# A change to a kernel

A Trainium2 kernel in raw Bass for eight cores. Each change is traced through the code before it is run; then its result is given, and at the end why.

## The inputs

From the reference program:

~~~python
D_MODEL = 2048
BATCH = 4
SEQ = 2048
DEPTH = 1
N_HEADS = 16
HEAD_DIM = 128
N_KV_GROUPS = 4
HEADS_PER_GROUP = N_HEADS // N_KV_GROUPS
ATTN_WIDTH = N_HEADS * HEAD_DIM
KV_WIDTH = N_KV_GROUPS * HEAD_DIM
CMP_BLOCK = 32
CMP_STRIDE = 16
CMP_HIDDEN = 256
SEL_BLOCK = 64
SEL_TOP_N = 8
SEL_QUERY_CHUNK = 64
WINDOW = 512
WIN_QBLOCK = 128
SCALE = HEAD_DIM ** -0.5
CONV_WIDTH = D_MODEL
CONV_K = 3
N_BRANCHES = 2
RMS_EPS = 1e-6
NEG_INF = -1e30
FORCED_SCORE = 1e4
IN_SPLIT_SIZES = (ATTN_WIDTH,
                  KV_WIDTH, KV_WIDTH,
                  KV_WIDTH, KV_WIDTH,
                  KV_WIDTH, KV_WIDTH,
                  3 * N_HEADS,
                  ATTN_WIDTH,
                  CONV_WIDTH, CONV_WIDTH, CONV_WIDTH,
                  CONV_WIDTH,
                  N_BRANCHES * D_MODEL)
N_IN = sum(IN_SPLIT_SIZES)
def setup_inputs(seed: int = 0) -> dict:
    key = jax.random.key(seed)
    ks = jax.random.split(key, 17)
    f32 = jnp.float32
    L = DEPTH
    nrm = lambda k, shape, fan: jax.random.normal(k, shape, f32) * (fan ** -0.5)
    return {
        "x": jax.random.normal(ks[0], (BATCH, SEQ, D_MODEL), f32),
        "norm_g": 1.0 + 0.02 * jax.random.normal(ks[1], (L, D_MODEL), f32),
        "w_in": nrm(ks[2], (L, D_MODEL, N_IN), D_MODEL),
        "b_in": 0.02 * jax.random.normal(ks[3], (L, N_IN), f32),
        "cmp_pe_k": 0.1 * jax.random.normal(ks[4], (L, CMP_BLOCK, HEAD_DIM), f32),
        "cmp_w1_k": nrm(ks[5], (L, CMP_BLOCK * HEAD_DIM, CMP_HIDDEN), CMP_BLOCK * HEAD_DIM),
        "cmp_w2_k": nrm(ks[6], (L, CMP_HIDDEN, HEAD_DIM), CMP_HIDDEN),
        "cmp_pe_v": 0.1 * jax.random.normal(ks[7], (L, CMP_BLOCK, HEAD_DIM), f32),
        "cmp_w1_v": nrm(ks[8], (L, CMP_BLOCK * HEAD_DIM, CMP_HIDDEN), CMP_BLOCK * HEAD_DIM),
        "cmp_w2_v": nrm(ks[9], (L, CMP_HIDDEN, HEAD_DIM), CMP_HIDDEN),
        "conv_w": nrm(ks[10], (L, CONV_K, CONV_WIDTH), CONV_K),
        "conv_b": 0.02 * jax.random.normal(ks[11], (L, CONV_WIDTH), f32),
        "p_attn": nrm(ks[12], (L, ATTN_WIDTH, D_MODEL), ATTN_WIDTH),
        "p_conv": nrm(ks[13], (L, CONV_WIDTH, D_MODEL), CONV_WIDTH),
        "w_o": nrm(ks[14], (L, D_MODEL, D_MODEL), D_MODEL),
        "final_g": 1.0 + 0.02 * jax.random.normal(ks[15], (D_MODEL,), f32),
    }
~~~

## The kernel

This version passes the check below. Parts that the changes do not touch are left out, as marked.

~~~python
import contextlib
import itertools
from collections import namedtuple
import numpy as np
import concourse.bass as bass
import concourse.mybir as mybir
from concourse.bass_utils import run_bass_kernel_spmd
F32 = mybir.dt.float32
BF16 = mybir.dt.bfloat16
AF = mybir.ActivationFunctionType
ALU = mybir.AluOpType
AX = mybir.AxisListType
D = 2048
S = 2048
OWN = 1024
N_IN = 19504
SCALE = 128 ** -0.5
NEG = -30000.0
EPS = 1e-6
OFF = dict(q=0, kc=2048, vc=2560, ks=3072, vs=3584, kw=4096, vw=4608, gn=5120, za=5168,
           u=7216, cc=9264, cb=11312, zc=13360, gm0=15408, gm1=17456)
FMSEG = [("q", 16), ("kc", 4), ("vc", 4), ("ks", 4), ("kw", 4), ("za", 16), ("u", 16), ("cc", 16),
         ("cb", 16), ("zc", 16), ("gm0", 16), ("gm1", 16)]
FMB = {}
_t = 0
for _n, _c in FMSEG:
    FMB[_n] = _t
    _t += _c
NFM = _t
CA_NG = NFM
CA_CW = CA_NG + 16
CA_CB = CA_CW + 48
CA_KV = CA_CB + 16
CA_CV = CA_KV + 16
CA_HV = CA_CV + 1
CA_PEK = CA_HV + 1
CA_PEV = CA_PEK + 32
CA_BGN = CA_PEV + 32
CA_N = CA_BGN + 48
PASS = 2.0 ** 127
LAST_SUMS = (3, 0, 1024), (6, 1024, 1792), (7, 1792, 2048)
PANEL_EX, PANEL_POST, PANEL_LAST = 2, 4, 6
FILL_BANKS = (2, 7)
CONV_EARLY = 2
X_BEHIND = {4: 0, 8: 3}
FIRST_PANELS = 4
Panel = namedtuple("Panel", "src slot after")
Chunk = namedtuple("Chunk", "seg panel col bank tile ci t0 n eng")
def plan_panels(w_in, p_attn, p_conv, w_o, w1k, w1v):
    all_ch = [(0, 512), (0, 512), (4, 512), (4, 512)]
    own_ch = [(0, 512), (512, 512)]
    conv_ch = [(0, 390), (3, 390), (6, 260)]
    panels, chunks, fills = [], [], []
    x_banks, gate_banks, own_banks = (itertools.cycle(b) for b in ((0, 1, 2, 3), (4, 5, 6), (1, 2, 3, 4, 5, 6, 0, 7)))
    value_banks, late_banks = itertools.cycle((3, 4, 5, 6)), itertools.cycle((7, 5, 6, 0, 1, 2, 3, 4))
    fill_bank = itertools.cycle(FILL_BANKS)
    def chunk(k, seg, rows, eng, bank):
        for tile, ci, t0, n in rows:
            col = {"ks": 0, "kw": 128}.get(seg, tile % 2 * 128 if n in (390, 260, 512) else 0)
            chunks.append(Chunk(seg, k, col, next(bank), tile, ci, t0, n, eng))
    def panel(src, slot, after=None):
        panels.append(Panel(src, slot, after))
        return len(panels) - 1
    def win(seg, pi, ncols=256, width=256):
        return w_in[:, OFF[seg] + pi * width:OFF[seg] + pi * width + ncols]
    def tiles(pi, chs):
        return [(pi * 2 + ct, ci, t0, n) for ct in range(2) for ci, (t0, n) in enumerate(chs)]
    for ci in (0, 2):
        for pi in range(4):
            seg = ("kc", "vc")[pi // 2]
            k = panel([win(seg, pi % 2)], (0, 1, PANEL_EX, PANEL_EX + 1)[pi]) if ci == 0 else pi
            for cj in (ci, ci + 1):
                for ct in range(2):
                    chunk(k, seg, [(pi % 2 * 2 + ct, cj) + all_ch[cj]], "act", x_banks)
    for half in range(4):
        seg, src = (("w1k", w1k), ("w1v", w1v))[half // 2]
        k = panel([src[half % 2 * 2048:(half % 2 + 1) * 2048, :]], (0, 1, PANEL_EX, PANEL_EX + 1)[half])
        chunk(k, seg, [(half % 2, 0, 0, 0)], None, itertools.repeat(None))
    def group(g, bank, value_bank):
        for pi in (2 * g, 2 * g + 1):
            chunk(panel([win("q", pi)], pi % 2), "q", tiles(pi, own_ch), "act", bank)
        k = panel([win("ks", g, 128, 128), win("kw", g, 128, 128)], 0)
        for seg in ("ks", "kw"):
            chunk(k, seg, [(g, ci, t0, n) for ci, (t0, n) in enumerate(all_ch)], "act", bank)
        k = panel([win("vs", g, 128, 128), win("vw", g, 128, 128)], 1)
        chunk(k, "vv", [(tt, g, 0, 256) for tt in range(16)], "dve", value_bank)
    chunk(panel([win("gn", 0, 48)], 1), "gn", [(2 * qt + 1, 0, 0, 48) for qt in range(8)], "dve", gate_banks)
    group(0, own_banks, value_banks)
    for g in (1, 2, 3):
        lo = len(chunks)
        group(g, fill_bank, fill_bank)
        fills.append(range(lo, len(chunks)))
    lo = len(chunks)
    for pi in range(CONV_EARLY):
        for j, seg in enumerate(("u", "cc", "cb")):
            chunk(panel([win(seg, pi)], (pi + j) % 2), seg, tiles(pi, own_ch if seg == "cb" else conv_ch),
                  "act" if seg == "u" else "dve", fill_bank)
    fills.append(range(lo, len(chunks)))
    turn = itertools.cycle([0, PANEL_POST, 1, PANEL_POST + 1])
    for pi in range(8):
        chunk(panel([win("za", pi)], next(turn), ("u", 0, 2) if pi == 1 else ("za", 0, 0)), "za", tiles(pi, own_ch), "act", late_banks)
    for pi in range(CONV_EARLY):
        chunk(panel([win("zc", pi)], next(turn)), "zc", tiles(pi, own_ch), "act", late_banks)
    for pi in range(CONV_EARLY, 8):
        chunk(panel([win("u", pi)], next(turn)), "u", tiles(pi, conv_ch), "act", late_banks)
        chunk(panel([win("cc", pi)], next(turn)), "cc", tiles(pi, conv_ch), "dve", late_banks)
        chunk(panel([win("cb", pi)], next(turn)), "cb", tiles(pi, own_ch), "dve", late_banks)
        chunk(panel([win("zc", pi)], next(turn)), "zc", tiles(pi, own_ch), "act", late_banks)
    for pi in range(8):
        cs = slice(pi * 256, pi * 256 + 256)
        chunk(panel([win("gm0", pi)], next(turn)), "gm0", tiles(pi, own_ch), "act", late_banks)
        chunk(panel([win("gm1", pi)], next(turn)), "gm1", tiles(pi, own_ch), "act", late_banks)
        chunk(panel([p_conv[:, cs]], next(turn)), "pc", tiles(pi, own_ch), "dve", late_banks)
        chunk(panel([p_attn[:, cs]], next(turn)), "pa", tiles(pi, own_ch), "dve", late_banks)
    cols = [w_o[:, pi * 256:(pi + 1) * 256] for pi in range(8)]
    for pi in range(4):
        chunk(panel([cols[pi]], next(turn)), "wo", [(qt, pi, qt * 128, 256) for qt in range(8)], "dve", late_banks)
    in_place = [panel([cols[4 + j]], PANEL_LAST + j, ("pa", 15, 1)) for j in range(3)] + [panel([cols[7]], next(turn))]
    for qt in range(8):
        for j, k in enumerate(in_place):
            chunk(k, "wo", [(qt, 4 + j, qt * 128, 256)], "dve", late_banks)
    index = {(c.seg, c.tile, c.ci): i for i, c in enumerate(chunks)}
    first, last, loads, after = [], [], [], []
    for k, p in enumerate(panels):
        used = [i for i, c in enumerate(chunks) if c.panel == k]
        first.append(used[0])
        last.append(used[-1])
        before = [j for j in range(k) if panels[j].slot == p.slot]
        loads.append(sum((2 if j >= FIRST_PANELS else 1) * len(panels[j].src) for j in before + [k]))
        after.append(last[before[-1]] if before else index.get(p.after))
    return panels, chunks, index, first, loads, after, fills
def fill_plan(chunks, fill, weights):
    plan = [[] for _ in weights]
    upto = list(itertools.accumulate(weights))
    unit = upto[-1] / sum(chunks[i].n for i in fill)
    at, s = 0, 0
    for i in fill:
        lo = 0
        for kc in range(16):
            while s + 1 < len(plan) and (at + chunks[i].n * (kc + 0.5) / 16) * unit > upto[s]:
                if kc > lo:
                    plan[s].append((i, lo, kc))
                    lo = kc
                s += 1
        plan[s].append((i, lo, 16))
        at += chunks[i].n
    return plan
def build_program():
    nc = bass.Bass("TRN2", target_bir_lowering=False)
    dt_in = lambda n, s: nc.dram_tensor(n, s, F32, kind="ExternalInput").ap()
# ... lines 151 to 163 left out
    seld = nc.dram_tensor("sel", [2, 2, 16 * 128], BF16, kind="Internal").ap()
    outd = nc.dram_tensor("out", [OWN, D], F32, kind="ExternalOutput").ap()
    panels, chunks, index, first, loads, after, fills = plan_panels(w_in, p_attn, p_conv, w_o, w1k, w1v)
    of_seg = lambda *segs: [i for i, c in enumerate(chunks) if c.seg in segs]
    mm_at = [i + 1 for i in range(len(chunks))]
    ea_at = list(itertools.accumulate(c.eng == "act" for c in chunks))
    ed_at = list(itertools.accumulate(c.eng == "dve" for c in chunks))
    with contextlib.ExitStack() as st:
        T = lambda name, shape, dt: st.enter_context(nc.sbuf_tensor("sb_" + name, shape, dt))
        sem = lambda name: st.enter_context(nc.semaphore(name))
        hT = T("hT", [128, 33024], BF16)
        R3 = T("R3", [128, 16384], BF16)
        KV = T("KV", [128, 32896], BF16)
# ... lines 177 to 199 left out
        psb = [st.enter_context(nc.psum_tensor("psum%d" % i, [128, 512], F32)) for i in range(8)]
# ... lines 201 to 237 left out
        assert PANEL_EX == 2
        d_pan = [sem("d_pan%d" % i) for i in range(len(pan))]
        d_half = [sem("d_half%d" % k) for k in range(FIRST_PANELS)]
        d_fg, d_out = sem("d_fg"), sem("d_out")
        d_res = [sem("d_res%d" % q) for q in range(8)]
        s_sq, s_rms, s_rstd, s_xn, s_tr, s_hn, s_init, s_halo, s_id = (
            sem("s_" + n) for n in ("sq", "rms", "rstd", "xn", "tr", "hn", "init", "halo", "id"))
        s_mm, s_ea, s_ed = sem("s_mm"), sem("s_ea"), sem("s_ed")
        s_warm = sem("s_warm")
        s_hb, s_hid, s_w2, s_cb = sem("s_hb"), sem("s_hid"), sem("s_w2"), sem("s_cb")
        s_gs = sem("s_gs")
        s_sc, s_sa, s_cut, s_pv, s_cch = (sem("s_" + n) for n in ("sc", "sa", "cut", "pv", "cch"))
        s_fs, s_fw = sem("s_fs"), sem("s_fw")
        s_msk, d_sel, d_turn = sem("s_msk"), sem("d_sel"), sem("d_turn")
        d_keep = [sem("d_keep%d" % i) for i in range(2)]
        s_za, s_cv, s_my = sem("s_za"), sem("s_cv"), sem("s_my")
        s_fsq, s_frs, s_fsc = sem("s_fsq"), sem("s_frs"), sem("s_fsc")
        s_lg, s_ls = sem("s_lg"), sem("s_ls")
        order = [8 * a + 2 * c + b for a in range(2) for b in range(2) for c in range(4)]
        def bias_col(seg, t):
            return cA[:, FMB[seg] + t:FMB[seg] + t + 1]
        def quad(a, ci):
            return a.rearrange("p (s two t) -> p s two t", two=2, t=128)[:, ci // 2 * 4:ci // 2 * 4 + 4, ci % 2, :]
        def smv(par, br, k):
            return sm[:, par, br, 4 * k:4 * k + 4]
        def unit_items(u):
            ql = 2 * (u % 8) + 1
            near = [0, 1] if ql == 1 else [0, 3, 1, 2] if ql == 3 else [ql - 4, ql - 3, ql, ql - 2, ql - 1]
            return [(2, kt) for kt in near] + [(1, ql)] + [(1, kt) for kt in range(ql)]
        n_items = [len(unit_items(u)) for u in range(32)]
        item0 = [0] + list(itertools.accumulate(n_items))
        items = [(u, j) for u in range(32) for j in range(n_items[u])]
        win_n = [sum(br == 2 for br, kt in unit_items(u)) for u in range(32)]
        win_end = [item0[u] + win_n[u] for u in range(32)]
        group0 = [item0[8 * g] for g in range(5)]
        weight = [2.0, 2.0, 1.5, 1.0, 1.0, 1.0, 1.0, 1.0]
        plans = [fill_plan(chunks, fills[g], [weight[u % 8] for u, j in items[group0[g]:group0[g + 1] - 6]])
                 for g in range(4)]
        def selects(u):
            return u < 32 and u % 8 >= 2
        def edge(it):
            u, j = items[it]
            ql = 2 * (u % 8) + 1
            br, kt = unit_items(u)[j]
            return "lo" if kt == ql else "hi" if br == 2 and kt == ql - 4 else None
        def masked(it):
            u, j = items[it]
            br, kt = unit_items(u)[j]
            return br == 1 and selects(u) and kt != 2 * (u % 8) + 1
        chosen = [u for u in range(32) if selects(u)]
        msk_at = list(itertools.accumulate(masked(it) for it in range(len(items))))
        def cmp_at(u, j):
            return u < 31 and j == ((0 if n_items[u] == 8 else 1) if selects(u + 1) else n_items[u] - 4)
        def cmp_values_at(u, j):
            return u < 31 and j == ((2 if n_items[u] == 8 else 3) if selects(u + 1) else n_items[u] - 2)
        def filling(u, j):
            plan = plans[u // 8]
            s = item0[u] + j - group0[u // 8]
            return plan[s] if s < len(plan) else []
        def filled(u, j):
            return [i for i, lo, hi in filling(u, j) if hi == 16]
        conv_from = [it for it, (u, j) in enumerate(items) for i in filled(u, j) if chunks[i].seg == "cc" and chunks[i].ci == 2]
        assert all(b - a > 5 for a, b in zip(conv_from, conv_from[1:]))
        ring = [("cs", 0), ("c0", 0), ("c1", 0), ("item", 0), ("item", 1)]
        for it, (u, j) in enumerate(items):
            ring += [("item", it + 2)] * (it + 2 < len(items))
            ring += [("cs", u + 1)] * cmp_at(u, j)
            ring += [("c0", u + 1)] * cmp_values_at(u, j)
# ... lines 306 to 308 left out
        cuts = [("cs", 0)] + [("item", it) for it in range(2) if edge(it)]
        for it, (u, j) in enumerate(items):
            cuts += [("item", it + 2)] * (it + 2 < len(items) and edge(it + 2) is not None)
            cuts += [("cs", u + 1)] * cmp_at(u, j)
        cut_at = {key: n + 1 for n, key in enumerate(cuts)}
        chain0 = [0] + list(itertools.accumulate(11 if selects(u) else 4 for u in range(32)))
        FN = 8
        cv_at, cv_n = {}, 0
        for c in chunks:
            steps = [(c.tile, k) for k in range(6)] if c.seg == "cc" and c.ci == 2 else []
            steps += [("z", c.tile, c.ci)] * (c.seg == "zc")
            for key in steps:
                cv_n += 1
                cv_at[key] = cv_n
        def pe_program(pe):
            def mm(out, lhsT, rhs, start, stop):
                return pe.matmul(out, lhsT=lhsT, rhs=rhs, start=start, stop=stop, skip_group_check=True)
            def transposes(tt):
                pe.wait_ge(s_xn, tt + 1)
                for half in range(2):
                    j = 2 * tt + half
                    if j >= 4:
                        pe.wait_ge(s_hn, j - 3)
                    pv = psb[4 + j % 4][:].bitcast(BF16)
                    for k8 in range(8):
                        kc = half * 8 + k8
                        t = pe.transpose(out=pv[:, k8 * 128:(k8 + 1) * 128], in_=xn[tt % 2][:, kc * 128:(kc + 1) * 128],
                                         identity=ident[:])
                    t.then_inc(s_tr, 1)
            def bank_free(i):
                used = [j for j in range(i) if chunks[j].bank == chunks[i].bank and chunks[j].eng]
                if used and chunks[used[-1]].eng == "act":
                    pe.wait_ge(s_ea, ea_at[used[-1]])
                elif used:
                    pe.wait_ge(s_ed, ed_at[used[-1]])
            def panel_ready(i):
                k = chunks[i].panel
                if first[k] == i:
                    if k < FIRST_PANELS:
                        pe.wait_ge(d_half[k], 16)
                    pe.wait_ge(d_pan[panels[k].slot], 16 * loads[k])
            def all_cols(c, kc):
                return (hown if c.ci % 2 else hctx)[:, kc, c.t0:c.t0 + 4, 2 * (c.ci % 2):2 * (c.ci % 2) + 128]
            def own_cols(c, kc):
                return hown[:, kc, 4 * c.ci:4 * c.ci + 4, 2:130]
            def halo_cols(c, kc):
                return hown[:, kc, c.t0:c.t0 + c.n // 130, :]
            def position(tt, kc):
                return hown[:, kc, tt // 2, 2:130] if tt % 2 else hctx[:, kc, tt // 2, :]
            def feature_chunk(i, cols, lo=0, hi=16):
                c = chunks[i]
                w = pan[panels[c.panel].slot]
                if lo == 0:
                    panel_ready(i)
                    bank_free(i)
                for kc in range(lo, hi):
                    rhs = cols(c, kc)
                    out = psb[c.bank][:, 0:c.n]
                    if c.seg not in ("pa", "pc"):
                        out = out.rearrange("p (s w) -> p s w", s=rhs.shape[1])
                    t = mm(out, w[:, kc, c.col:c.col + 128], rhs, kc == 0, kc == 15)
                if hi == 16:
                    t.then_inc(s_mm, 1)
            def token_chunk(i, rows, lo=0, hi=16):
                c = chunks[i]
                w = pan[panels[c.panel].slot]
                if lo == 0:
                    panel_ready(i)
                    bank_free(i)
                for kc in range(lo, hi):
                    t = mm(psb[c.bank][:, 0:c.n], rows(c.tile, kc), w[:, kc, 0:c.n], kc == 0, kc == 15)
                if hi == 16:
                    t.then_inc(s_mm, 1)
            def compress(seg, src, bank, pe_off):
                lo = index[seg, 0, 0]
                pe.wait_ge(s_ea, ea_at[index["kc" if seg == "w1k" else "vc", 3, 3]])
                for half in range(2):
                    panel_ready(lo + half)
                    w = pan[panels[chunks[lo + half].panel].slot]
                    for il in range(16):
                        i = half * 16 + il
                        for hc in range(2):
                            mm(psb[bank + 2][:, hc:hc + 1], w[:, il, hc * 128:(hc + 1) * 128],
                               peT[:, pe_off + i:pe_off + i + 1], i == 0 and hc == 0, i == 31)
                            t = mm(psb[bank + hc][:, 0:508].rearrange("p (g n) -> p g n", g=4),
                                   w[:, il, hc * 128:(hc + 1) * 128],
                                   src[:, i % 16, :, i // 16:i // 16 + 127], i == 0, i == 31)
                    t.then_inc(s_mm, 1)
            def compressed_keys():
                for hc in range(2):
                    pe.wait_ge(s_hid, hc + 1)
                    t = mm(psb[0][:, 0:508].rearrange("p (g n) -> p g n", g=4), w2[:, hc, :], hid[:, :, hc, :],
                           hc == 0, hc == 1)
                t.then_inc(s_w2, 1)
            def compressed_values():
                for hc in range(2):
                    pe.wait_ge(s_hid, 2 + hc + 1)
                    for g in range(4):
                        t = mm(psb[7][0:127, g * 128:(g + 1) * 128], hid[:, g, hc, :], w2[:, 2 + hc, :],
                               hc == 0 and g == 0, hc == 1)
                t.then_inc(s_w2, 1)
            pe.wait_ge(s_id, 2)
            for tt in range(4):
                transposes(tt)
            later = {1: (4, 5, 6, 7), 9: (8,), 10: (9,), 11: (10,), 12: (11,), 13: (12,), 14: (13,), 15: (14,), 17: (15,)}
            for n, i in enumerate(of_seg("kc", "vc")):
                pe.wait_ge(s_hn, 8 * chunks[i].ci + 8)
                feature_chunk(i, all_cols)
                for tt in later.get(n, ()):
                    transposes(tt)
            pe.wait_ge(d_pe, 16)
            pe.wait_ge(d_w2, 16)
            pe.wait_ge(s_hn, 32)
            compress("w1k", kcR, 4, 0)
            compress("w1v", vcR, 1, 32)
            compressed_keys()
            for i in of_seg("gn"):
                token_chunk(i, position)
            compressed_values()
            for n, i in enumerate([i for i in of_seg("q", "ks", "kw") if i < fills[0][0]]):
                if n == 6:
                    pe.wait_ge(s_cb, 2)
                feature_chunk(i, own_cols if chunks[i].seg == "q" else all_cols)
            def fill(u, j):
                for i, lo, hi in filling(u, j):
                    seg = chunks[i].seg
                    if seg == "vv":
                        token_chunk(i, position, lo, hi)
                    else:
                        feature_chunk(i, {"q": own_cols, "cb": own_cols, "u": halo_cols, "cc": halo_cols}.get(seg, all_cols),
                                      lo, hi)
            def ring_bank(key):
                n = ring_no[key]
                if n >= 2:
                    pe.wait_ge(s_sa, n - 1)
                return psb[n % 2]
            def cmp_scores(u):
                g, qt = divmod(u, 8)
                if qt == 0 and g:
                    pe.wait_ge(s_ea, ea_at[fills[g - 1][-1]])
                    pe.wait_ge(s_ed, ed_at[fills[g - 1][-1]])
                ps = ring_bank(("cs", u))[0:127, 0:512].rearrange("p (h q) -> p h q", h=4)
                mm(ps, kcbT[:, g, :], qT[:, 4 * g:4 * g + 4, qt * 128:(qt + 1) * 128], True, True).then_inc(s_sc, 1)
            def cmp_values(u, k, heads):
                pe.wait_ge(s_cut, cut_at["cs", u])
                ps = ring_bank((k, u))
                for n, h in enumerate(heads):
                    t = mm(ps[:, n * 161:(n + 1) * 161], ex[0:127, u % 2, h * 128:(h + 1) * 128], vcb[0:127, u // 8, :],
                           True, True)
                t.then_inc(s_sc, 1)
            def score(it):
                u, j = items[it]
                g, qt = divmod(u, 8)
                br, kt = unit_items(u)[j]
                ps = ring_bank(("item", it))[:, 0:512].rearrange("p (h q) -> p h q", h=4)
                rq = qT[:, 4 * g:4 * g + 4, qt * 128:(qt + 1) * 128]
                mm(ps, (kTb if br == 1 else kwT)[:, g, kt * 128:(kt + 1) * 128], rq, True, True).then_inc(s_sc, 1)
            def values(it):
                u, j = items[it]
                br, kt = unit_items(u)[j]
                if edge(it):
                    pe.wait_ge(s_cut, cut_at["item", it])
                elif masked(it):
                    pe.wait_ge(s_msk, msk_at[it])
                else:
                    pe.wait_ge(s_sa, sa_at["item", it])
                a = j == 0 if br == 2 else it == win_end[u]
                z = it == win_end[u] - 1 if br == 2 else j == n_items[u] - 1
                if a and u:
                    pe.wait_ge(s_fs if br == 1 else s_fw, FN * u)
                for h in range(4):
                    b = (3 if br == 1 else 5) + h // 2
                    t = mm(psb[b][:, (h % 2) * 129:(h % 2) * 129 + 129], pT[it % 3][:, h * 128:(h + 1) * 128],
                           vals[:, u // 8, br - 1, kt, :], a and h % 2 == 0, z)
                t.then_inc(s_pv, 1)
            for tt in range(16):
                if tt == 2:
                    pe.wait_ge(s_ea, ea_at[index["kw", 0, 3]])
                    cmp_scores(0)
                if tt == 8:
                    cmp_values(0, "c0", (0, 1, 2))
                    cmp_values(0, "c1", (3,))
                if tt >= 14:
                    score(tt - 14)
                token_chunk(index["vv", tt, 0], position)
            pe.wait_ge(s_halo, 1)
            pe.wait_ge(s_ed, ed_at[index["vv", 15, 0]])
            for it, (u, j) in enumerate(items):
                if it + 2 < len(items):
                    score(it + 2)
                if cmp_at(u, j):
                    cmp_scores(u + 1)
                if cmp_values_at(u, j):
                    cmp_values(u + 1, "c0", (0, 1, 2))
                fill(u, j)
                if cmp_values_at(u, j):
                    cmp_values(u + 1, "c1", (3,))
                values(it)
            for n, i in enumerate(of_seg("za")):
                if n == 1:
                    pe.wait_ge(s_fw, FN * 32)
                if n == 3:
                    pe.wait_ge(s_sa, len(ring))
                if n == 6:
                    pe.wait_ge(s_fs, FN * 32)
                feature_chunk(i, own_cols)
            for i in [i for i in of_seg("u", "cc", "cb", "zc") if i > fills[3][-1]]:
                feature_chunk(i, halo_cols if chunks[i].seg in ("u", "cc") else own_cols)
            for i in of_seg("gm0", "gm1", "pc", "pa"):
                if i == index["pc", 0, 0]:
                    pe.wait_ge(s_cv, cv_n)
                if i == index["pa", 0, 0]:
                    pe.wait_ge(s_za, 32)
                mixed = dict(pa=oT, pc=ycT).get(chunks[i].seg)
                feature_chunk(i, own_cols if mixed is None else lambda c, kc: mixed[:, kc, c.t0:c.t0 + 512])
            for i in of_seg("wo"):
                rows = lambda qt, kc: yT[:, kc, qt * 128:(qt + 1) * 128]
                if i == index["wo", 0, 0]:
                    pe.wait_ge(s_my, 28)
                    token_chunk(i, rows, 0, 14)
                    pe.wait_ge(s_my, 32)
                    token_chunk(i, rows, 14, 16)
                else:
                    token_chunk(i, rows)
        def act_program(act):
            def stat_ops(tt):
                act.wait_ge(d_x[tt % 4], 16 * (tt // 4 + 1))
                if tt:
                    act.wait_ge(s_sq, tt)
                act.activation(out=sq, in_=xb[tt % 4], func=AF.Square, accum_out=stat[:, tt:tt + 1]).then_inc(s_sq, 1)
                act.wait_ge(s_sq, tt + 1)
                act.activation(out=stat[:, 16 + tt:17 + tt], in_=stat[:, tt:tt + 1], func=AF.Sqrt, scale=1.0 / D,
                               bias=EPS).then_inc(s_rms, 1)
# ... lines 542 to 545 left out
            def evac(i, out, func, bias):
                c = chunks[i]
                act.wait_ge(s_mm, mm_at[i])
                return act.activation(out=out, in_=psb[c.bank][:, 0:c.n], func=func, bias=bias)
            def keys(i):
                c = chunks[i]
                act.wait_ge(s_mm, mm_at[i])
                act.activation(out=quad((kTb if c.seg == "ks" else kwT)[:, c.tile, :], c.ci),
                               in_=psb[c.bank][:, 0:512].rearrange("p (s t) -> p s t", s=4), func=AF.Identity,
                               bias=bias_col(c.seg, c.tile)).then_inc(s_ea, 1)
            def queries(i):
                c = chunks[i]
                evac(i, qT[:, c.tile, c.t0:c.t0 + 512], AF.Identity, bias_col("q", c.tile)).then_inc(s_ea, 1)
            def conv_u(i):
                c = chunks[i]
                if c.tile >= 2:
                    act.wait_ge(s_cv, cv_at[c.tile - 2, 5])
                evac(i, ub[c.tile % 2][:, c.t0 * 130:c.t0 * 130 + c.n], AF.Identity, bias_col("u", c.tile)).then_inc(s_ea, 1)
            def by_phase(i):
                c = chunks[i]
                dst = kcR if c.seg == "kc" else vcR
                by_n = dst[:, :, c.tile, :].rearrange("p r (s two n) -> p r s two n", two=2, n=8)
                act.wait_ge(s_mm, mm_at[i])
                act.activation(out=by_n[:, :, c.t0:c.t0 + 4, c.ci % 2, :],
                               in_=psb[c.bank][:, 0:512].rearrange("p (s n r) -> p r s n", s=4, r=16), func=AF.Identity,
                               bias=bias_col(c.seg, c.tile)).then_inc(s_ea, 1)
            def hidden(seg, n):
                bank = (4, 1)[n]
                act.wait_ge(s_hb, n + 1)
                act.wait_ge(s_mm, mm_at[index[seg, 1, 0]])
                if n:
                    act.wait_ge(s_w2, 1)
                for hc in range(2):
                    act.activation(out=hid[:, :, hc, :], in_=psb[bank + hc][:, 0:508].rearrange("p (g n) -> p g n", g=4),
                                   func=AF.Silu, bias=hb[:, hc:hc + 1]).then_inc(s_hid, 1)
# ... lines 581 to 586 left out
            hidden("w1v", 1)
            act.wait_ge(s_ed, ed_at[index["gn", 15, 0]])
            act.activation(out=gsig[:], in_=gsig[:], func=AF.Sigmoid).then_inc(s_gs, 1)
            for i in of_seg("q", "ks", "kw"):
                if i < fills[0][0]:
                    (queries if chunks[i].seg == "q" else keys)(i)
            def cmp_copy(u, k, h0, hn):
                n = ring_no[k, u]
                if u:
                    act.wait_ge(s_cch, chain0[u])
                if u >= 2:
                    act.wait_ge(s_fs, FN * (u - 1))
                act.wait_ge(s_sc, n + 1)
                act.activation(out=oc[:, u % 2, h0:h0 + hn, :],
                               in_=psb[n % 2][:, 0:161 * hn].rearrange("p (h c) -> p h c", h=hn),
                               func=AF.Identity).then_inc(s_sa, 1)
            def cmp_exp(u):
                n = ring_no["cs", u]
                act.wait_ge(s_sc, n + 1)
                act.activation(out=ex[0:127, u % 2, :], in_=psb[n % 2][0:127, 0:512], func=AF.Exp,
                               bias=cA[0:127, CA_CV:CA_CV + 1], scale=SCALE).then_inc(s_sa, 1)
            def item_exp(it):
                n = ring_no["item", it]
                u, j = items[it]
                act.wait_ge(s_sc, n + 1)
                if it >= 3:
                    act.wait_ge(s_pv, it - 2)
                if unit_items(u)[j][1] == 0:
                    act.activation(out=pT[it % 3][:], in_=psb[n % 2][:, 0:512], func=AF.Exp,
                                   bias=cA[:, CA_KV:CA_KV + 1], scale=SCALE).then_inc(s_sa, 1)
                else:
                    act.activation(out=pT[it % 3][:], in_=psb[n % 2][:, 0:512], func=AF.Exp, scale=SCALE).then_inc(s_sa, 1)
            cmp_exp(0)
            cmp_copy(0, "c0", 0, 3)
            cmp_copy(0, "c1", 3, 1)
            item_exp(0)
            item_exp(1)
            for it, (u, j) in enumerate(items):
                if it + 2 < len(items):
                    item_exp(it + 2)
                if cmp_at(u, j):
                    cmp_exp(u + 1)
                if cmp_values_at(u, j):
                    cmp_copy(u + 1, "c0", 0, 3)
                for i in filled(u, j):
                    if chunks[i].seg == "q":
                        queries(i)
                    elif chunks[i].seg in ("ks", "kw"):
                        keys(i)
                    elif chunks[i].seg == "u":
                        conv_u(i)
                if cmp_values_at(u, j):
                    cmp_copy(u + 1, "c1", 3, 1)
            for n, i in enumerate(of_seg("za")):
                if n >= 2:
                    act.wait_ge(s_za, n - 1)
                evac(i, pT[n % 2][:], AF.Silu, bias_col("za", chunks[i].tile)).then_inc(s_ea, 1)
            for i in of_seg("u", "zc"):
                c = chunks[i]
                if c.seg == "u":
                    if i > fills[3][-1]:
                        conv_u(i)
                else:
                    if c.tile:
                        act.wait_ge(s_cv, cv_at["z", c.tile - 1, c.ci])
                    evac(i, zs[c.ci], AF.Silu, bias_col("zc", c.tile)).then_inc(s_ea, 1)
            act.wait_ge(s_cv, cv_n)
            for i in of_seg("gm0", "gm1"):
                c = chunks[i]
                if c.tile >= 2:
                    act.wait_ge(s_my, 2 * (c.tile - 2) + c.ci + 1)
                evac(i, (g0 if c.seg == "gm0" else g1)[:, c.tile % 2, c.ci, :], AF.Sigmoid,
                     bias_col(c.seg, c.tile)).then_inc(s_ea, 1)
            for qt in range(7):
                for half in range(2):
                    f = 4 * qt + 2 * half
                    act.wait_ge(s_ed, ed_at[index["wo", qt, 4 * half + 3]])
                    if f:
                        act.wait_ge(s_fsq, f)
                    act.activation(out=wk[:, 0:1024], in_=resid[:, qt, half * 1024:half * 1024 + 1024], func=AF.Square,
                                   accum_out=stat[:, 48 + half:49 + half]).then_inc(s_fsq, 1)
                    act.wait_ge(s_fsq, f + 1)
# ... lines 669 to 674 left out
            for n, (ci, lo, hi) in enumerate(LAST_SUMS):
                f = 28 + 2 * n
                act.wait_ge(s_ed, ed_at[index["wo", 7, ci]])
                act.wait_ge(s_fsq, f)
                act.activation(out=wk[:, 0:hi - lo], in_=resid[:, 7, lo:hi], func=AF.Square,
                               accum_out=stat[:, 48 + n:49 + n]).then_inc(s_fsq, 1)
                act.wait_ge(s_fsq, f + 1)
                last = n == len(LAST_SUMS) - 1
                act.activation(out=stat[:, 63:64] if last else stat[:, 51 + n:52 + n], in_=stat[:, 48 + n:49 + n],
                               func=AF.Sqrt if last else AF.Identity, scale=1.0 / D,
# ... lines 685 to 689 left out
        def dve_program(dve):
            def normed(tt):
                dve.wait_ge(s_rms, tt + 1)
                dve.reciprocal(out=stat[:, 32 + tt:33 + tt], in_=stat[:, 16 + tt:17 + tt]).then_inc(s_rstd, 1)
                if tt >= 2:
                    dve.wait_ge(s_tr, 2 * (tt - 1))
                dve.wait_ge(s_rstd, tt + 1)
                dve.tensor_scalar(out=xn[tt % 2], in0=xb[tt % 4], scalar1=stat[:, 32 + tt:33 + tt], scalar2=None,
                                  op0=ALU.mult).then_inc(s_xn, 1)
            def gained(tt):
                for half in range(2):
                    j = 2 * tt + half
                    dve.wait_ge(s_tr, j + 1)
                    pos = order[tt]
                    to = hown[:, :, pos // 2, 2:130] if pos % 2 else hctx[:, :, pos // 2, :]
                    dve.tensor_tensor(
                        out=to[:, half * 8:half * 8 + 8, :],
                        in0=psb[4 + j % 4][:].bitcast(BF16).rearrange("p (k t) -> p k t", k=8),
                        in1=cA[:, CA_NG + half * 8:CA_NG + half * 8 + 8].unsqueeze(2).to_broadcast([128, 8, 128]),
                        op=ALU.mult).then_inc(s_hn, 1)
# ... lines 710 to 712 left out
            for tt in range(16):
                gated = tt + 1 in X_BEHIND
                if tt + 1 < 16 and not gated:
                    normed(tt + 1)
                gained(tt)
# ... lines 718 to 721 left out
            def compressed(seg, n):
                dve.wait_ge(s_mm, mm_at[index[seg, 1, 0]])
                if n:
                    dve.wait_ge(s_hid, 2)
                dve.tensor_copy(out=hb[:], in_=psb[(6, 3)[n]][:, 0:2]).then_inc(s_hb, 1)
            def compressed_out(seg, n):
                dve.wait_ge(s_w2, n + 1)
                if seg == "w1k":
                    dve.tensor_copy(out=kcbT[:], in_=psb[0][:, 0:508].rearrange("p (g n) -> p g n", g=4)).then_inc(s_cb, 1)
                else:
                    dve.tensor_copy(out=vcb[0:127, :, 0:128],
                                    in_=psb[7][0:127, 0:512].rearrange("p (g d) -> p g d", g=4)).then_inc(s_cb, 1)
# ... lines 734 to 742 left out
            def both_values(i):
                c = chunks[i]
                dve.wait_ge(s_mm, mm_at[i])
                dve.tensor_tensor(out=vals[:, c.ci, :, c.tile, 0:128],
                                  in0=psb[c.bank][:, 0:256].rearrange("p (w d) -> p w d", w=2), in1=bvv[:, c.ci, :, :],
                                  op=ALU.add).then_inc(s_ed, 1)
            for n, i in enumerate(of_seg("gn")):
                dve.wait_ge(s_mm, mm_at[i])
                dve.tensor_tensor(out=gsig[:, n, :], in0=psb[chunks[i].bank][:, 0:48], in1=cA[:, CA_BGN:CA_BGN + 48],
                                  op=ALU.add).then_inc(s_ed, 1)
            compressed_out("w1v", 1)
            for tt in range(8):
                both_values(index["vv", tt, 0])
            dve.wait_ge(s_init, 5)
            dve.wait_ge(s_ed, ed_at[index["gn", 15, 0]])
            dve.wait_ge(d_cC, 16)
            dve.wait_ge(s_gs, 1)
# ... lines 760 to 800 left out
            def chain(u):
                for k in range(5) if selects(u) else (0, 4):
                    chain_step(u, k)
            def finish_step(u, br, k):
# ... lines 805 to 808 left out
                if k == 0:
                    dve.wait_ge(s_pv, item0[u + 1] if br == 1 else win_end[u])
                    if u >= 2:
                        dve.wait_ge(f, FN * (u - 1))
# ... lines 813 to 836 left out
            def finish(u, br):
                for k in range(3):
                    finish_step(u, br, k)
            def mask(it):
                u, j = items[it]
                kt = unit_items(u)[j][1]
                p = pT[it % 3][:].rearrange("p (h q) -> p h q", h=4)
                if j == win_n[u] + 1:
                    dve.wait_ge(d_keep[u % 2], 32 * sum(v % 2 == u % 2 for v in chosen[:chosen.index(u) + 1]))
                dve.wait_ge(s_sa, sa_at["item", it])
                dve.tensor_tensor(out=p, in0=p, in1=keep[:, u % 2, kt, :].unsqueeze(1).to_broadcast([128, 4, 128]),
                                  op=ALU.min).then_inc(s_msk, 1)
            def conv(i):
                c = chunks[i]
                ut, yt = ub[c.tile % 2], yb[c.tile % 4]
                if c.seg == "cc":
                    sl = ut[:, c.t0 * 130:c.t0 * 130 + c.n]
                    dve.wait_ge(s_ea, ea_at[index["u", c.tile, c.ci]])
                    dve.wait_ge(s_mm, mm_at[i])
                    dve.scalar_tensor_tensor(out=sl, in0=psb[c.bank][:, 0:c.n], scalar=bias_col("cc", c.tile), in1=sl,
                                             op0=ALU.add, op1=ALU.mult).then_inc(s_ed, 1)
                elif c.seg == "cb":
                    sl = yt[:, c.t0:c.t0 + 512]
                    dve.wait_ge(s_cv, cv_at[c.tile, 5])
                    dve.wait_ge(s_mm, mm_at[i])
                    dve.scalar_tensor_tensor(out=sl, in0=psb[c.bank][:, 0:c.n], scalar=bias_col("cb", c.tile), in1=sl,
                                             op0=ALU.add, op1=ALU.mult).then_inc(s_ed, 1)
                else:
                    dve.wait_ge(s_ed, ed_at[index["cb", c.tile, c.ci]])
                    dve.wait_ge(s_ea, ea_at[i])
                    dve.tensor_tensor(out=ycT[:, c.tile, c.t0:c.t0 + 512], in0=yt[:, c.t0:c.t0 + 512], in1=zs[c.ci],
                                      op=ALU.mult).then_inc(s_cv, 1)
            for tt in range(8, 16):
                both_values(index["vv", tt, 0])
            def conv_step(tile, k):
                ut, yt = ub[tile % 2], yb[tile % 4]
# ... lines 873 to 875 left out
                if k == 0:
                    dve.wait_ge(s_ed, ed_at[index["cc", tile, 2]])
                    dve.tensor_scalar(out=ut[:, 0:2], in0=ut[:, 0:2], scalar1=cA[:, CA_HV:CA_HV + 1], scalar2=None,
                                      op0=ALU.mult).then_inc(s_cv, 1)
# ... lines 880 to 891 left out
            chain(0)
            for it, (u, j) in enumerate(items):
                for tile in range(2 * CONV_EARLY):
                    if 1 <= it - conv_from[tile] <= 5:
                        conv_step(tile, it - conv_from[tile])
                for k in range(5):
                    if selects(u) and selects(u + 1) and cmp_values_at(u, j - 1 - k):
                        chain_step(u + 1, k)
                for k in range(3):
                    if selects(u) and j == n_items[u] - 3 + k:
                        finish_step(u, 2, k)
                if it + 2 < len(items) and masked(it + 2):
                    mask(it + 2)
                for i in filled(u, j):
                    if chunks[i].seg == "vv":
                        both_values(i)
                    elif chunks[i].seg in ("cc", "cb"):
                        conv(i)
                        if chunks[i].seg == "cc" and chunks[i].ci == 2:
                            conv_step(chunks[i].tile, 0)
                if cmp_values_at(u, j) and not (selects(u) and selects(u + 1)):
                    chain(u + 1)
                if not selects(u) and it == win_end[u] - 1:
                    finish(u, 2)
                if j == n_items[u] - 1:
                    finish(u, 1)
            for n, i in enumerate(of_seg("za")):
                c = chunks[i]
                sl = oT[:, c.tile, c.t0:c.t0 + 512]
                if n == 0:
                    dve.wait_ge(d_turn, 16 * 32)
                dve.wait_ge(s_ea, ea_at[i])
                dve.tensor_tensor(out=sl, in0=sl, in1=pT[n % 2][:], op=ALU.mult).then_inc(s_za, 1)
            for i in of_seg("cc", "cb", "zc"):
# ... lines 926 to 930 left out
            for i in of_seg("pc", "pa"):
                c = chunks[i]
                gate, gb = ("gm0", g0) if c.seg == "pa" else ("gm1", g1)
                sl = gb[:, c.tile % 2, c.ci, :]
                dve.wait_ge(s_ea, ea_at[index[gate, c.tile, c.ci]])
                dve.wait_ge(s_mm, mm_at[i])
                dve.tensor_tensor(out=sl, in0=psb[c.bank][:, 0:c.n], in1=sl, op=ALU.mult).then_inc(s_ed, 1)
                if c.seg == "pa":
                    dve.wait_ge(s_ed, ed_at[i])
                    dve.tensor_tensor(out=yT[:, c.tile, c.t0:c.t0 + 512], in0=g1[:, c.tile % 2, c.ci, :], in1=sl,
                                      op=ALU.add).then_inc(s_my, 1)
            def scaled(qt):
                dve.wait_ge(s_fsq, 4 * qt + 4)
                dve.reciprocal(out=stat[:, 40 + qt:41 + qt], in_=stat[:, 56 + qt:57 + qt]).then_inc(s_frs, 1)
                dve.wait_ge(s_frs, qt + 1)
                for half in range(2):
                    sl = resid[:, qt, half * 1024:half * 1024 + 1024]
                    dve.scalar_tensor_tensor(out=sl, in0=sl, scalar=stat[:, 40 + qt:41 + qt],
                                             in1=fgb[:, half * 1024:half * 1024 + 1024], op0=ALU.mult,
                                             op1=ALU.mult).then_inc(s_fsc, 1)
            for i in of_seg("wo"):
# ... lines 952 to 955 left out
                dve.wait_ge(s_mm, mm_at[i])
                dve.tensor_tensor(out=sl, in0=psb[c.bank][:, 0:256], in1=sl, op=ALU.add).then_inc(s_ed, 1)
                if c.ci == 4 and c.tile:
                    if c.tile == 1:
                        dve.wait_ge(d_fg, 16)
                    scaled(c.tile - 1)
                if c.tile == 7 and c.ci >= 6:
                    for n, (ci, lo, hi) in enumerate(LAST_SUMS):
                        if ci == 3 and c.ci == 6 or ci == c.ci:
                            dve.wait_ge(s_ed, ed_at[index["wo", 7, ci]])
                            if ci < 7:
                                dve.wait_ge(s_fsq, 29 + 2 * n)
# ... lines 968 to 1007 left out
            def cut(it):
                lo = edge(it) == "lo"
                p = pT[it % 3][:].rearrange("p (h q) -> p h q", h=4)
                pool.wait_ge(s_sa, sa_at["item", it])
                pool.affine_select(out=p, in_=p, pattern=[[0, 4], [1 if lo else -1, 128]], compare_op=ALU.is_ge,
                                   fill=0.0, base=0 if lo else -1, channel_multiplier=-1 if lo else 1).then_inc(s_cut, 1)
            def cmp_cut(u):
                p = ex[0:127, u % 2, :].rearrange("p (h q) -> p h q", h=4)
                qt = u % 8
                pool.wait_ge(s_sa, sa_at["cs", u])
                pool.affine_select(out=p, in_=p, pattern=[[0, 4], [1, 128]], compare_op=ALU.is_ge, fill=0.0,
                                   base=128 * (2 * qt + 1) - 31, channel_multiplier=-16).then_inc(s_cut, 1)
# ... lines 1020 to 1043 left out
        def sp_program(sp):
# ... lines 1045 to 1053 left out
            def turned(u):
                g, qt = divmod(u, 8)
                sp.wait_ge(s_fs, FN * (u + 1))
                sp.dma_start_transpose(out=oT[:, 4 * g:4 * g + 4, qt * 128:(qt + 1) * 128], in_=obf[:]).then_inc(d_turn, 16)
            def kept(u):
# ... lines 1059 to 1068 left out
                for two in range(2):
                    sp.dma_start(out=keep[64 * two:64 * two + 64, par, 0:tiles, :].rearrange("p k q -> p (k q)"),
                                 in_=seld[par, two:two + 1, 0:tiles * 128].to_broadcast([64, tiles * 128])).then_inc(d_keep[par], 16)
            for u in range(32):
                if u:
# ... lines 1074 to 1104 left out
def own_rows(h):
    return np.arange(S).reshape(16, 128)[h::2].reshape(-1)
# ... lines 1107 to 1129 left out
_NC_CACHE = {}
# ... lines 1131 to 1140 left out
    for seg, cnt in FMSEG:
# ... lines 1142 to 1169 left out
        m.update(xctx=np.ascontiguousarray(xc), cA=np.ascontiguousarray(cA), cB=cB, cC=cC)
# ... lines 1171 to 1180 left out
~~~

## The check

Each version is built for the chip and then run in the instruction-level simulator with its race detector on. The run must end, and the outputs must be finite and agree with the reference within bounds. A version can fail by a data race, a semaphore race, a deadlock, NaN or inf, wrong values, a read of memory that it has not written, or a refusal by the build. The simulator fills memory that was never written with NaN and refuses most reads of bytes that still belong to an earlier tile. The race detector takes semaphore waits and drains, with what follows from them, as order. Queue order serves between TensorE's matmuls and transposes, except in the row-tile case below; on another engine it does not order a compute instruction's write after an earlier compute instruction's read, whatever the distance. It also counts as data races, when nothing orders them, two engines on one PSUM bank and 32-partition quadrant, reads included; two matmuls from different row tiles of one tiling mode into one bank and quadrant; and two Pool instructions in which different Q7 cores both read or both write the same 16 partitions, the cores being counted from each operand's start partition. A wait on an engine's compute instruction covers its earlier compute instructions. Most reads of SBUF or PSUM bytes last written under another tensor's name are refused, padding included.

## Change 1, to the kernel above

~~~diff
--- before.py
+++ after.py
@@ -52,7 +52,7 @@
     conv_ch = [(0, 390), (3, 390), (6, 260)]
     panels, chunks, fills = [], [], []
     x_banks, gate_banks, own_banks = (itertools.cycle(b) for b in ((0, 1, 2, 3), (4, 5, 6), (1, 2, 3, 4, 5, 6, 0, 7)))
-    value_banks, late_banks = itertools.cycle((3, 4, 5, 6)), itertools.cycle((7, 5, 6, 0, 1, 2, 3, 4))
+    value_banks, late_banks = itertools.cycle((3, 4, 5, 6)), itertools.cycle((5, 6, 0, 1, 3, 4, 7, 2))
     fill_bank = itertools.cycle(FILL_BANKS)
     def chunk(k, seg, rows, eng, bank):
         for tile, ci, t0, n in rows:
@@ -95,10 +95,13 @@
         for j, seg in enumerate(("u", "cc", "cb")):
             chunk(panel([win(seg, pi)], (pi + j) % 2), seg, tiles(pi, own_ch if seg == "cb" else conv_ch),
                   "act" if seg == "u" else "dve", fill_bank)
-    fills.append(range(lo, len(chunks)))
     turn = itertools.cycle([0, PANEL_POST, 1, PANEL_POST + 1])
     for pi in range(8):
-        chunk(panel([win("za", pi)], next(turn), ("u", 0, 2) if pi == 1 else ("za", 0, 0)), "za", tiles(pi, own_ch), "act", late_banks)
+        k = panel([win("za", pi)], next(turn), ("u", 0, 2) if pi == 1 else ("za", 0, 0))
+        chunk(k, "za", tiles(pi, own_ch)[:2], "act", late_banks if pi else fill_bank)
+        if pi == 0:
+            fills.append(range(lo, len(chunks)))
+        chunk(k, "za", tiles(pi, own_ch)[2:], "act", late_banks)
     for pi in range(CONV_EARLY):
         chunk(panel([win("zc", pi)], next(turn)), "zc", tiles(pi, own_ch), "act", late_banks)
     for pi in range(CONV_EARLY, 8):
@@ -271,7 +274,7 @@
         win_end = [item0[u] + win_n[u] for u in range(32)]
         group0 = [item0[8 * g] for g in range(5)]
         weight = [2.0, 2.0, 1.5, 1.0, 1.0, 1.0, 1.0, 1.0]
-        plans = [fill_plan(chunks, fills[g], [weight[u % 8] for u, j in items[group0[g]:group0[g + 1] - 6]])
+        plans = [fill_plan(chunks, fills[g], [weight[u % 8] for u, j in items[group0[g]:group0[g + 1]]])
                  for g in range(4)]
         def selects(u):
             return u < 32 and u % 8 >= 2
@@ -435,7 +438,7 @@
                     if seg == "vv":
                         token_chunk(i, position, lo, hi)
                     else:
-                        feature_chunk(i, {"q": own_cols, "cb": own_cols, "u": halo_cols, "cc": halo_cols}.get(seg, all_cols),
+                        feature_chunk(i, {"q": own_cols, "cb": own_cols, "za": own_cols, "u": halo_cols, "cc": halo_cols}.get(seg, all_cols),
                                       lo, hi)
             def ring_bank(key):
                 n = ring_no[key]
@@ -445,8 +448,7 @@
             def cmp_scores(u):
                 g, qt = divmod(u, 8)
                 if qt == 0 and g:
-                    pe.wait_ge(s_ea, ea_at[fills[g - 1][-1]])
-                    pe.wait_ge(s_ed, ed_at[fills[g - 1][-1]])
+                    pe.wait_ge(s_ea, ea_at[index["kw", g, 3]])
                 ps = ring_bank(("cs", u))[0:127, 0:512].rearrange("p (h q) -> p h q", h=4)
                 mm(ps, kcbT[:, g, :], qT[:, 4 * g:4 * g + 4, qt * 128:(qt + 1) * 128], True, True).then_inc(s_sc, 1)
             def cmp_values(u, k, heads):
@@ -472,6 +474,8 @@
                     pe.wait_ge(s_msk, msk_at[it])
                 else:
                     pe.wait_ge(s_sa, sa_at["item", it])
+                if j == 0 and u >= 8:
+                    pe.wait_ge(s_ed, ed_at[index["vv", 2 * (u % 8) + 1, u // 8]])
                 a = j == 0 if br == 2 else it == win_end[u]
                 z = it == win_end[u] - 1 if br == 2 else j == n_items[u] - 1
                 if a and u:
@@ -505,9 +509,11 @@
                     cmp_values(u + 1, "c1", (3,))
                 values(it)
             for n, i in enumerate(of_seg("za")):
-                if n == 1:
+                if n < 2:
+                    continue
+                if n == 2:
                     pe.wait_ge(s_fw, FN * 32)
-                if n == 3:
+                if n == 4:
                     pe.wait_ge(s_sa, len(ring))
                 if n == 6:
                     pe.wait_ge(s_fs, FN * 32)
~~~

### Trace

1. Hunks in order.
 - `late_banks` now cycles 5,6,0,1,3,4,7,2.
 - The za panels are split into two `chunk` calls. The first two chunks of panel 0 (tile 0, ci 0 and 1) take `fill_bank` (2,7) and join `fills[3]`.
 - `plans` spreads each fill over all items of its group instead of all but six.
 - `fill` maps za to `own_cols`.
 - `cmp_scores` waits `s_ea` for kw of group g; its `s_ed` wait is removed.
 - `values` waits `s_ed` for `vv` at j == 0, u >= 8.
 - PE's za loop skips n < 2 and moves the `s_fw` wait to n == 2 and the `s_sa` wait to n == 4.

2. Late banks. za n = 2..7 take banks 5,6,0,1,3,4. Banks 5 and 6 hold window sums, freed by `s_fw` at n == 2. Banks 0 and 1 are the score ring, freed by `s_sa, len(ring)` at n == 4. Banks 3 and 4 are freed by `s_fs` at n == 6. n = 8 and 9 take banks 7 and 2, where `bank_free` finds the earlier fill users. Each bank's wait precedes its first use.

3. Item counts. Per u%8 the lengths are 4,8,11,13,15,17,19,21, which sum to 108; 4 groups give 432 items. Weights sum to 8+16+16.5+13+15+17+19+21 = 125.5.

4. The removed `s_ea` wait. In group g the last act chunk is kw ci 3, and the vv chunks after it are dve, so `ea_at[fills[g-1][-1]]` equals `ea_at[index["kw", g, 3]]`. q, ks and kw make up 8192 of 12288 columns, so kw ends near weight 83.7, inside u%8 = 5. `cmp_scores` of the next group runs at u%8 = 7, j = 17. PE has issued those chunks by then and ACT evacuates them in its own loop, so the wait can be met.

5. The removed `s_ed` wait. Does every read of `vals` still follow its write? Unit u reads kt up to 2*(u%8)+1. The new wait names exactly that tile, at the first `values` of each u, and `ed_at` rises with tt. For u = 8 it names tile 1, for u = 15 tile 15. `both_values` writes both branches at once. The group-1 vv chunks all finish by item 107, and DVE reaches them before `finish(7, 1)`, which needs only `values` up to 107. Neither a cycle nor an uncovered read remains here.

6. Fill 3 and the assertion on `conv_from`. Columns: two panel rounds of 2080+2080+2048 = 12416, plus 1024 of za, total 13440; unit = 125.5/13440 = 0.009338.
 - cc tile 0 ends at 3120; the last kc midpoint is 3112, weight 29.06. u%8 = 2 starts at index 12 with steps of 1.5 from 24, so the index is 15 (upto 30).
 - cc tile 1: 4152, weight 38.77, index 21 (upto 39). The gap is 6, and `b - a > 5` holds.
 - Tiles 2 and 3: 9320 and 10360, weights 87.03 and 96.74, indices 69 and 79.
 - cb tile 0 finishes its first chunk at index 25, after step 5 of tile 0 at index 20. cb tile 2 does so at about 83, after 74.
 The build passes this assert and DVE does not wait on its own later steps.

7. Where the za chunks land. za (0,0) ends at 12928; its last midpoint 12912 gives weight 120.57. From index 22 (upto 40.5) each item adds 1, so the index is 103, item 324+103 = 427. za (0,1): 13424, weight 125.35, index 107, item 431. PE therefore signals `s_mm` for za (0,0) inside item 427, before `values(427)`. For za (0,1) the signal is before `values(431)` but after `values(430)`.

8. Who evacuates them? ACT's item loop acts only on q, ks, kw and u in `filled`, and DVE's on vv, cc and cb. za stays for ACT's loop after the items: `evac(i, pT[n % 2][:], AF.Silu, ...)`. The count in `s_ea` is consistent, because both za chunks come after all fill-3 u chunks. The two chunks keep their banks until then, and no later fill chunk needs them, so this is no deadlock.

9. Is `pT[0]` free when ACT writes za n = 0? Last users: items 429, 430, 431 use `pT[0]`, `pT[1]`, `pT[2]` (429 = 3*143). Waits ACT has made before the write:
 - `item_exp(431)`: `act.wait_ge(s_pv, it - 2)` = 429, which covers `values(0)` to `values(428)`.
 - `item_exp(431)` also waits on the score of 431. PE issues `score(it + 2)` at it = 429, before `values(429)`.
 - The za evacuation waits `s_mm, mm_at[i]`, which by step 7 fires in item 427.
 - `if n >= 2: act.wait_ge(s_za, n - 1)` is skipped for n = 0.
 None of these covers `values(429)`, whose matmuls read `pT[429 % 3]`. Before the change za (0,0) was issued after all items, and TensorE matmuls complete in program order (the Trainium skill's TensorE page), so its `s_mm` covered the read. That cover is gone.

10. DVE is involved too. Item 429 is u = 31, j = 18: five window items, then (1,15), then kt 0.., so j = 18 is kt 12. That is not the diagonal and `selects(31)` is true, so it is masked: `mask(429)` reads and writes `pT[0]` with `ALU.min`. ACT waits on nothing after that mask. The Silu output can land before the mask or before the value matmuls, and `values(429)` would then use gate data as probabilities. This is a write after unordered accesses on two other engines.

11. The same question for n = 1. `pT[1]` was last read by `values(430)`. za (0,1) finishes in item 431, after `values(430)` on PE, and `values(430)` itself waited on its mask. The `s_mm` wait covers it.

12. The panel with `after` ("za", 0, 0). Panel pi = 3 is the first in slot PANEL_POST + 1, so its load is gated on za (0,0), which now ends in item 427 rather than after all items. If that slot overlays memory that attention still reads, the load races too. The definition of `pan` is left out, so this stays a second suspicion.

13. Weighing. Steps 2 to 6 close: the build asserts hold and no wait cycle shows. Step 9 is fixed by printed lines on every schedule: ACT's write to `pT[0]` is unordered against `values(429)` and `mask(429)`, which the race detector should report. Wrong values are only a possible consequence. The forecast is a data race on `pT[0]`, with the panel load in step 12 as a possible further one.

Verdict before the run: it fails with a data race (chance of passing: 4 in 100).

### Result

The version failed with a data race.

~~~text
RaceCondition: Single-core race (core 0)
WRITE(sb_KV) without proper synchronization with prior op READ(sb_KV) which is PE instruction #6051, but this WRITE is only synchronized with PE instructions through #6036. The current op is SDMA packets on SWDGE queue 0 (qPoolDynamic) engines 0,1,2,3,4,5,6,7,8,9,10,11,12,13,14,15 (#88 on engine 0).
Prior Instruction I-7523 :  PE Matmult out=[dt.float32@psum4_set+129:[[512, 128], [1, 129]]] in=[dt.bfloat16@sb_KV_set+30187:[[32896, 128], [1, 129]], dt.bfloat16@sb_pT2_set+384:[[512, 128], [1, 128]]] start_tensor_calc=False stop_tensor_calc=False tile_size=(128, 128) tile_position=(0, 0)  update:S[s_pv]++1
Current Instruction I-19875 :  PL DMACopy out=[dt.bfloat16@sb_KV_set+28672:[[32896, 128], [256, 8], [1, 256]]] in=[dt.float32@w_in_set+5936:[[19504, 128], [2496512, 8], [1, 256]]] queue=qPoolDynamic mode=Copy oob_is_err=True cce_op=AluOpType.bypass single_packet=False ant_dge_precooked=False  update:S[d_pan5]+=16
  Fil
~~~

## Trying a fix

Step 12: the write, d_pan5 from column 5936 (za panel 3), fills KV from 28672. The read at 30187 is group 3, kt 11: values(428), #6051, fifteen matmuls behind #6036, likely the awaited za (0,0). Step 9's pT[0] race needs its own s_pv wait. The message is cut.

~~~diff
--- before.py
+++ after.py
@@ -98,5 +98,5 @@
     turn = itertools.cycle([0, PANEL_POST, 1, PANEL_POST + 1])
     for pi in range(8):
-        k = panel([win("za", pi)], next(turn), ("u", 0, 2) if pi == 1 else ("za", 0, 0))
+        k = panel([win("za", pi)], next(turn), ("u", 0, 2) if pi == 1 else ("za", 1, 0))
         chunk(k, "za", tiles(pi, own_ch)[:2], "act", late_banks if pi else fill_bank)
         if pi == 0:
@@ -647,4 +647,6 @@
                 if n >= 2:
                     act.wait_ge(s_za, n - 1)
+                elif n == 0:
+                    act.wait_ge(s_pv, len(items))
                 evac(i, pT[n % 2][:], AF.Silu, bias_col("za", chunks[i].tile)).then_inc(s_ea, 1)
             for i in of_seg("u", "zc"):
~~~

Chunk za (1,0) is the first that PE issues after values(431), so the panel load follows every read of vals. The wait for all 432 counts of s_pv puts ACT's write behind values(429) and, through its s_msk wait, mask(429). No value matmul waits for a za evacuation, so no cycle appears. The early za chunks stay in the fill. The risk is a left-out line on SP or Pool that still takes za (0,0) as the end of attention. Chance of passing: 82 in 100.

The patched version passed the check.

The run confirms that the two edits together pass; neither was tested alone, and the patched version was not run on a chip. The patch cures the load's fault, and by the printed lines also step 9's race. It keeps the early za matmuls and gives up loading za panel 3 during the last items. ACT's wait for `len(items)` is slightly wide, since 430 counts cover `values(429)`. The line with which the load waits on the gate chunk is left out, but the message fits it: after the last matmul of za (0,0) PE issues six more fill matmuls, one score matmul and the eight of `values(427)` and `values(428)`, which makes fifteen, from #6036 to #6051.

## Why change 1 failed

By the check, only waits and drains, with what follows from them, order a DMA's write after a compute engine's reads. Before the change the gate chunk followed every item on PE, so its completion covered all reads of `vals`. For `pT[0]`, a write from another engine likewise needs a wait that covers the last readers; the same PE order used to give it. A chip could overwrite live values, though timing decides whether it does.

The trace in hindsight. The outcome was reached mainly by another cause: step 9's `pT[0]` race decided it, while the reported write appears in step 12 only as "a second suspicion". Step 13's ranking, "the panel load in step 12 as a possible further one", is false: that load is what the detector reported. Step 12 rested on the left-out `pan`; the message settles its doubt, since slot 5 overlays `sb_KV` bytes that `values` reads. The counts in steps 3, 6 and 7 (108, 13440, items 427 and 431) hold on recount. Step 9's race follows from the printed lines, but no run reported it.

To carry over. When a chunk that serves as a load's `after` gate is issued earlier, check which reads of the load's target memory, and of the chunk's output buffer, its completion used to cover.
